# A change to a kernel

A Trainium2 kernel in raw Bass. Each change is traced through the code before it is run; then its result is given, and at the end why.

## The inputs

From the reference program:

~~~python
D_MODEL = 1024
BATCH = 1
SEQ = 512
DEPTH = 1
CTX_LEN = 256
GRID_W = 64
D_MIX = D_MODEL
HEAD_DIM = 64
ATT_HEADS = 8
ATT_KV_HEADS = 2
GQA_GROUP = ATT_HEADS // ATT_KV_HEADS
D_ATT = ATT_HEADS * HEAD_DIM
D_ATT_KV = ATT_KV_HEADS * HEAD_DIM
ATT_SCALE = HEAD_DIM ** -0.5
ROPE_THETA = 10000.0
ROPE_PAIRS = HEAD_DIM // 4
Q_BLOCK = 128
RWKV_HEADS = 8
RWKV_HEAD = 64
D_RWKV = RWKV_HEADS * RWKV_HEAD
D_DECAY_LORA = 64
D_AAA_LORA = 64
D_GATE_LORA = 128
D_RWKV_IN = 3 * D_RWKV + D_DECAY_LORA + D_AAA_LORA + D_GATE_LORA
D_IN = D_ATT + 2 * D_ATT_KV + D_RWKV_IN
ATT_CUTS = (D_ATT, D_ATT + D_ATT_KV, D_ATT + 2 * D_ATT_KV)
RWKV_CUTS = (D_RWKV, 2 * D_RWKV, 3 * D_RWKV, 3 * D_RWKV + D_DECAY_LORA,
             3 * D_RWKV + D_DECAY_LORA + D_AAA_LORA)
N_EXPERTS = 16
CAPACITY_FACTOR = 2
D_EXPERT = D_MODEL
N_MOD = 6
LN_EPS = 1e-5
RMS_EPS = 1e-6
GN_EPS = 64e-5
L2_EPS = 1e-12
ALPHA = (2.0 * DEPTH) ** 0.25
BETA = (8.0 * DEPTH) ** -0.25
DEPTH_2 = 2
N_HEADS_DIL = 6
def setup_inputs(seed=0):
    out = dict(first_inputs(seed))
    for name, value in second_inputs(seed + 1).items():
        if name != "x":
            out[name + "_2"] = value
    return out
def setup_inputs(seed=0):
    import zlib
    import numpy as np
    out = dict(_drawn_inputs(seed))
    spreads = {}
    factors = {'q_gain': 8.0,
     'k_gain': 8.0,
     'decay_up': 8.0,
     'lnx_g': 4.031,
     'lnx_b': 8.0,
     'diff_subln_gain_2': 4.851}
    for name, (base, spread) in spreads.items():
        noise = np.random.default_rng([zlib.crc32(name.encode()), seed]).standard_normal(out[name].shape)
        drawn = base * np.exp(spread * noise) if base else spread * noise
        out[name] = __import__('jax').numpy.asarray(drawn.astype(out[name].dtype))
    for name, factor in factors.items():
        out[name] = (out[name] * factor).astype(out[name].dtype)
    return out
~~~

## The kernel

This version passes the check below. Parts that the changes do not touch are left out, as marked.

~~~python
from contextlib import ExitStack
import math
import numpy as np
import concourse.bass as bass
from concourse import mybir
F32 = mybir.dt.float32
F32R = mybir.dt.float32r
ALU = mybir.AluOpType
ACT = mybir.ActivationFunctionType
AX = mybir.AxisListType
P = 128
D = 1024
KD = D // P
T, TC = 512, 256
NT, NTC = T // P, TC // P
# ... lines 16 to 19 left out
NE, CAP = 16, 64
# ... lines 21 to 78 left out
    def past(self, *key):
        lane, n = self.known.get(key, ("pe", 0))
        assert not self.final or key in self.known, key
        return self.sems[lane], n
class Lane:
    def __init__(self, name, engine, sem, marks):
        self.name, self.engine, self.sem, self.marks = name, engine, sem, marks
        self.wait_ge = engine.wait_ge
        self.n = 0
    def did(self, ins, *key):
        self.n += 1
        if key:
            self.marks.now[key] = (self.name, self.n)
# ... lines 92 to 95 left out
def build(nc, a, out, known, final, upto, debug):
    ctx = ExitStack()
    marks = Marks(known, final)
    with ctx:
# ... lines 100 to 105 left out
        arena = ctx.enter_context(nc.sbuf_tensor("arena", [P, ARENA - RING_WORDS], F32))
        twins = {}
        def parts_of(name, off, words):
            if name not in twins:
                twins[name] = nc.alloc_sbuf_tensor_at(name, [P, words], F32R, offset=arena_at + 4 * off)
            t = twins[name]
            def view(at, *shape):
                assert off <= at and at + int(np.prod(shape)) <= off + words
                return shaped(t[:, at - off:at - off + int(np.prod(shape))], shape)
            return view
        banks = ctx.enter_context(nc.psum_tensor("banks", [P, 8, 512], F32))
# ... lines 117 to 122 left out
        def region(off, *shape):
            n = int(np.prod(shape))
            if off < RING_WORDS:
                assert off + n <= RING_WORDS, (off, shape)
                return shaped(ring[:, off:off + n], shape)
            assert off + n <= ARENA, (off, shape)
            return shaped(arena[:, off - RING_WORDS:off - RING_WORDS + n], shape)
        ring_r = parts_of("ring_r", 0, RING_WORDS)
# ... lines 131 to 151 left out
        past = marks.past
        V, S, TE, G = nc.vector, nc.scalar, nc.tensor, nc.gpsimd
        views = {"final_x": None}
        def program(l_):
# ... lines 156 to 219 left out
            def split(l, name, v, unit, depth):
# ... lines 221 to 226 left out
                    l.did(S.activation(hi, x_, ACT.Copy).then_inc(l.sem, 1), name, "hi", v)
                else:
                    l.wait_ge(*past(name, "hi", v))
                    l.did(V.tensor_tensor(lo, x_, hi, ALU.subtract).then_inc(l.sem, 1), name, "lo", v)
            def three(view, parts, start=True, stop=True):
# ... lines 232 to 234 left out
                return [("m", view, x_, y_, start and i == 0, stop and i == len(ms) - 1) for i, (x_, y_) in enumerate(ms)]
            def products(name, groups, act_extra=None, dve_extra=None, pool_fn=None, units=(), depth=2, fence=True, before=None, presplit=0, begun=None):
# ... lines 237 to 240 left out
                def f_pe(l):
                    for i, g in enumerate(groups):
                        if g is None:
                            continue
                        if i >= 8:
                            l.wait_ge(*past(name, "read", i - 8 if groups[i - 8] else i - 16))
# ... lines 247 to 259 left out
                        for j, m in enumerate(ms):
# ... lines 261 to 273 left out
                        if "behind" in g:
                            g["behind"](l)
                def reader(who):
                    def f(l):
# ... lines 278 to 280 left out
                        for i, g in enumerate(groups):
# ... lines 282 to 291 left out
                                g["read"](l, banks[:, i % 8, :])
                                l.name_last(name, "read", i)
                            if who == "dve" and "then" in g:
                                g["then"](l)
                        extra = act_extra if who == "act" else dve_extra
                        if extra:
# ... lines 298 to 308 stand in the diff
                def read(l, bank):
                    if l is act:
                        l.did(S.activation(dst, view(bank), ACT.Copy).then_inc(l.sem, 1))
                    else:
                        l.did(V.tensor_copy(dst, view(bank)).then_inc(l.sem, 1))
                return read
            def acc(view, pairs):
                n = len(pairs)
                return [("m", view, x, y, i == 0, i == n - 1) for i, (x, y) in enumerate(pairs)]
# ... lines 318 to 330 left out
            def norm_stage(name, src, dst, tiles, need, affine=None, into=None):
# ... lines 332 to 335 left out
                def f_dve(l):
# ... lines 337 to 349 left out
                    for i in range(tiles):
                        l.did(V.tensor_scalar(dst(i), src(i), mv[:, i, 0:1], rs[:, i:i + 1], ALU.subtract, ALU.mult).then_inc(l.sem, 1))
# ... lines 352 to 484 left out
            mods = Mods("mods1", list(enumerate(first_mods)), *front_mod)
# ... lines 486 to 541 left out
            in_mix_r, in_hT_r = parts_of("mix_r", mixT_at, KD * T), parts_of("in_hT_r", w_in_hT, KD * NALL)
            m.at += -m.at % 8
            in_r = parts_of("in_r", m.at, KD * TC + 4096)
# ... lines 545 to 551 left out
            groups, units = [], []
# ... lines 553 to 559 left out
            for c0 in (0, 256, 512):
                u, hi, lo, n = unit(c0, 256)
                for t in range(NTA if c0 == 512 else NT):
                    dst = qkv[:, t, c0:c0 + 256] if t < NT else kvc[:, t - NT, :]
                    groups.append({"loads": [n], "unit": u, "by": "act", "read": copy_out(dst, lambda b: b[:, 0:256]),
                                   "mms": three(lambda b: b[:, 0:256], [
                                       (h_parts(k, t * P, (t + 1) * P), (hi[:, k, :], lo[:, k, :])) for k in range(KD)])})
            groups, whole = groups[8:], groups[:8]
            groups[4]["after"] = [("h", "ctx_lo", 3)]
            for i in range(4):
                groups[i]["after"] = [("h", "read", 1, i)]
            for j in range(NRW):
                u, hi, lo, n = unit(768 + j * P, P)
                for t0, t1, o in ((0, T, 1), (T, NALL, 3)):
# ... lines 574 to 578 left out
                    groups.append({"loads": [n], "unit": u, "by": "act", "read": read,
                                   "mms": three(lambda b, n=t1 - t0: b[:, 0:n], [
                                       ((hi[:, k, :], lo[:, k, :]), h_parts(k, t0, t1)) for k in range(KD)])})
                groups[-1]["then"] = lambda l, j=j: shift(l, j)
# ... lines 583 to 595 left out
            def w_lo(l, u):
                x_, lo, hi, _ = units[u]
                l.wait_ge(*past("w_in", "hi", u))
                l.did(V.tensor_tensor(lo, x_, hi, ALU.subtract).then_inc(l.sem, 1), "w_in", "lo", u)
# ... lines 600 to 679 left out
            def h_dve(l):
# ... lines 681 to 689 left out
                for k in range(KD):
# ... lines 691 to 694 left out
                    l.did(V.tensor_tensor(h_lo[:, k, lat], hT[:, k, lat], h_hi_of(k, 0, T), ALU.subtract).then_inc(l.sem, 1), "h", "lo", k)
# ... lines 696 to 698 left out
                for c in range(4):
# ... lines 700 to 705 left out
                    l.did(V.tensor_tensor(h_lo[:, ks, ctxs], hT[:, ks, ctxs], ctx_hi[:, ks, :], ALU.subtract).then_inc(l.sem, 1), "h", "ctx_lo", c)
# ... lines 707 to 711 left out
            products("w_in", groups, units=units, fence=False, presplit=3)
            pass
            def attention(name, pairs, width, score, val, dst, scale, bufs, bias=None, lam=None, need=(), mid=None, pool_fn=None,
# ... lines 715 to 725 left out
                groups = lambda k: range((2 * n_key[steps[k][1]] + 3) // 4)
# ... lines 727 to 732 left out
                for k in range(N):
                    for g in groups(k):
# ... lines 735 to 742 left out
                def scores(l, k, which=(0, 1)):
# ... lines 744 to 751 left out
                    both = [[(sc_view(u, s, width(units[u][1]))[:, c:c + n], q, kk)
                             for s, pieces in enumerate(score(*units[u])) for q, kk, c, n in pieces]
# ... lines 754 to 764 left out
                            l.did(ins.then_inc(l.sem, 1), name, "S", 2 * k + v)
# ... lines 766 to 771 left out
                def f_pe(l):
                    if not prior:
                        first_scores(l)
                    def unread(k):
                        b, c = tb_of[k, 0]
                        if nset == 1:
                            return
                        if c >= 3:
                            l.wait_ge(*past(name, "T", *by_cnt[c - 3]))
                        elif prior and k == 0:
                            prior["turn"](l)
                        for i in range(3):
                            TE.matmul(banks[:, b, 0:P], ident, ident, start=True, stop=True)
# ... lines 785 to 790 left out
                    def turn(k):
                        unread(k)
# ... lines 793 to 796 left out
                        for g in groups(k):
# ... lines 798 to 800 left out
                            for m, (v, j) in enumerate(tiles(k)[4 * g:4 * g + 4]):
                                ins = TE.transpose(banks[:, b, m * P:(m + 1) * P], sb(2 * k + v)[:, j * P:(j + 1) * P], ident)
                            l.did(ins.then_inc(l.sem, 1), name, "turned", k, g)
                    def values(k):
# ... lines 805 to 809 left out
                        for g in groups(k):
# ... lines 811 to 818 left out
                    for k in range(N + 2):
# ... lines 820 to 835 left out
                        if 2 <= k <= N:
                            unread(k - 1)
# ... lines 838 to 847 left out
                def f_dve(l):
# ... lines 849 to 869 left out
                    if bias is None:
                        for k in range(N + 1):
# ... lines 872 to 876 left out
                            if k < N:
                                for u in (2 * k, 2 * k + 1):
                                    l.wait_ge(*past(name, "S", u))
                                    if u >= NB:
                                        l.wait_ge(*past(name, "turned", (u - NB) // 2, groups((u - NB) // 2)[-1]))
# ... lines 882 to 884 left out
                    for u in range(2 * N + lag):
                        if u < 2 * N:
# ... lines 887 to 889 left out
                            if u >= NB:
                                k = (u - NB) // 2
                                l.wait_ge(*past(name, "turned", k, groups(k)[-1]))
# ... lines 893 to 914 left out
                def f_act(l):
# ... lines 916 to 928 left out
                    def evac(k):
                        for g in groups(k):
# ... lines 931 to 937 left out
                                               banks[:, tb_of[k, g][0], 0:m * P], ACT.Copy).then_inc(l.sem, 1), name, "T", k, g)
# ... lines 939 to 973 left out
            def part_two():
# ... lines 975 to 993 left out
                def qk_dve(l):
# ... lines 995 to 1027 left out
                    for t in range(NT):
# ... lines 1029 to 1038 left out
                        l.did(V.tensor_tensor(t1, r1, r2, ALU.subtract).then_inc(l.sem, 1))
# ... lines 1040 to 1057 left out
                def turn_qk(first_scores):
                    def f_pe(l):
# ... lines 1060 to 1068 left out
                        for p in range(4):
# ... lines 1070 to 1073 left out
                            for t in range(NT):
                                for e, h in enumerate(PAIRED[p]):
# ... lines 1076 to 1135 left out
            def part_three():
# ... lines 1137 to 1347 left out
                def over_act(l, ts, ready, name):
                    l.wait_ge(*ready)
                    l.did(S.activation(sq[:, :, ts], sq[:, :, ts], ACT.Ln).then_inc(l.sem, 1))
                    l.wait_ge(*l.own())
                    l.did(S.activation(sq[:, :, ts], sq[:, :, ts], ACT.Exp, scale=-0.5).then_inc(l.sem, 1), ro, name)
                def kkn_scaled(l, ts, ready):
                    l.wait_ge(*ready)
                    l.did(V.tensor_tensor(kkn[:, :, ts], kkn[:, :, ts], sq[:, :, ts], ALU.mult).then_inc(l.sem, 1), "kkn", ts.start)
# ... lines 1356 to 1431 left out
                D_ = lambda n: base.at + n * D
# ... lines 1433 to 1469 left out
                def mean_dve(l, t):
# ... lines 1471 to 1475 left out
                    l.did(V.tensor_tensor(heads8(ytm[:, t, :]), heads8(ytm[:, t, :]), over8(mu8[:, t, :]), ALU.subtract).then_inc(l.sem, 1),
# ... lines 1477 to 1507 left out
                def step(n):
# ... lines 1509 to 1512 left out
                    def step_pe(l):
                        def own_products(d):
# ... lines 1515 to 1521 left out
                            for j in range(4):
                                for h, hs in enumerate(halves64):
# ... lines 1524 to 1526 left out
                        def gram(q):
# ... lines 1528 to 1537 left out
                            for e in range(2):
                                for h, hs in enumerate(halves64):
# ... lines 1540 to 1616 left out
                        def for_w(k, d):
# ... lines 1618 to 1623 left out
                            for q in range(4 * d, 4 * d + 4):
                                if k:
                                    TE.matmul(banks[:, d, js(q)], RA(k, d)[:, q % 4, 0:P], state[:, d, q % 4, :], start=True, stop=False)
                                for h, hs in enumerate(halves64):
# ... lines 1628 to 1630 left out
                        def for_u(k, d):
# ... lines 1632 to 1636 left out
                            for q in range(4 * d, 4 * d + 4):
                                for h, hs in enumerate(halves64):
# ... lines 1639 to 1641 left out
                        def for_y(k, d):
# ... lines 1643 to 1646 left out
                            for q in range(4 * d, 4 * d + 4):
                                TE.matmul(banks[:, d, js(q)], RA(k, d)[:, q % 4, P:256], state[:, d, q % 4, :], start=True, stop=False)
                                for h, hs in enumerate(halves64):
# ... lines 1650 to 2053 left out
            def part_four():
                D_ = lambda n: base.at + n * D
                x1, g1, b1 = views["ln1"]
                xh_at, gt_at, xin_at, g1_at, hid_at = D_(4), D_(8), D_(12), D_(20), D_(24)
                tmpx = region(D_(15) + 64, 512)
                sm = Stack(hid_at + 3 * D)
                rw, rwm = sm.take(KD, NE), sm.take(KD, NE)
                slots = sm.take(CAP)
                crow = sm.take(NE)
# ... lines 2063 to 2071 left out
                aff = stats[:, 120:184].rearrange("p (t e) -> p t e", e=NE)
                rank = stats[:, 184:248].rearrange("p (t e) -> p t e", e=NE)
# ... lines 2074 to 2077 left out
                xh_r, mix_r = parts_of("xh_r", xh_at, NT * D), parts_of("mix_r", mixT_at, KD * T)
                xh_hi, xh_lo = mix_r(mixT_at, NT, D), xh_r(xh_at, NT, D)
                g1_r, gt_r = parts_of("g1_r", g1_at, NT * NE * CAP), parts_of("gt_r", gt_at, NE // 2 * T)
                G1, GT = g1_r(g1_at, NT, NE * CAP), gt_r(gt_at, NE // 2, T)
                G1_f = G1.bitcast(F32)
                aff_r = parts_of("aff_r", hid_at + 5 * D, 2 * NT * NE)(hid_at + 5 * D, NT, NE // 2, 2, 2)
# ... lines 2084 to 2090 left out
                def out_pe(l):
# ... lines 2092 to 2112 left out
                    def logits(t):
                        l.wait_ge(*past(wt, "xhT", t))
                        o = banks[:, 2, t * NE:(t + 1) * NE]
# ... lines 2116 to 2145 left out
                    for k in range(KD):
                        ins = TE.matmul(banks[0:1, 6, 0:NE], modcol[:, 24 + k, 0:1], rw[:, k, :], start=(k == 0), stop=(k == KD - 1))
# ... lines 2148 to 2153 left out
                    def unread(count):
                        for i in range(count):
                            TE.matmul(banks[:, 3, :], ident, ident.unsqueeze(1).to_broadcast([P, 4, P]), start=True, stop=True)
# ... lines 2157 to 2162 left out
                    unread(1)
# ... lines 2164 to 2166 left out
                    unread(1)
                    turn(3)
                    logits(0)
                    unread(1)
                    unread_half()
                    logits(3)
                    unread(2)
                    l.wait_ge(*past(wt, "aff"))
                    for t in range(NT):
                        ins = TE.transpose(banks[0:NE, 1, t * P:(t + 1) * P], aff[:, t, :], ident)
                    l.did(ins.then_inc(l.sem, 1), wt, "affT")
                    for r in range(CAP // 8):
                        l.wait_ge(*past(wt, "round", r))
                        unread(2)
                    l.wait_ge(*past(wt, "rank_rows"))
                    for t in range(NT):
                        ins = TE.transpose(banks[:, 2, t * NE:(t + 1) * NE], work[0:NE, 0, t * P:(t + 1) * P], ident[0:NE, 0:NE])
                    l.did(ins.then_inc(l.sem, 1), wt, "rank_cols")
                    unread(3)
                def out_act(l):
# ... lines 2187 to 2214 left out
                    l.did(S.activation(crow[0:1, :], banks[0:1, 6, 0:NE], ACT.Copy).then_inc(l.sem, 1), wt, "crow")
# ... lines 2216 to 2229 left out
                def out_pool(l):
# ... lines 2231 to 2233 left out
                    for t in range(NT):
                        l.wait_ge(*past("xh_hi", t))
                        l.did(G.tensor_tensor(xh_lo[:, at_xh[t], :], xh[:, at_xh[t], :], xh_hi[:, t, :], ALU.subtract).then_inc(l.sem, 1), "xh_lo", t)
                def out_dve(l):
# ... lines 2238 to 2246 left out
                    def first_norm(t):
# ... lines 2248 to 2257 left out
                        l.did(V.scalar_tensor_tensor(out=x1[:, t, :], in0=x1[:, t, :], scalar=mv[:, 0, t, 0:1], in1=g1,
                                                     op0=ALU.subtract, op1=ALU.mult).then_inc(l.sem, 1))
# ... lines 2260 to 2267 left out
                        l.did(V.tensor_scalar(xh[:, at_xh[t], :], x1[:, t, :], mv[:, 1, t, 0:1], rs[:, 1, t:t + 1], ALU.subtract, ALU.mult)
# ... lines 2269 to 2287 left out
                    lg = banks[:, 2, 0:64].rearrange("p (t e) -> p t e", e=NE)
                    l.did(V.reduce_max(mx4, lg, axis=AX.X).then_inc(l.sem, 1))
                    l.wait_ge(*l.own())
                    l.did(V.tensor_tensor(aff, lg, mx4.unsqueeze(2).to_broadcast([P, NT, NE]), ALU.subtract).then_inc(l.sem, 1), wt, "shifted")
# ... lines 2292 to 2296 left out
                    l.did(V.tensor_tensor(aff, aff, sm4.unsqueeze(2).to_broadcast([P, NT, NE]), ALU.mult).then_inc(l.sem, 1), wt, "aff")
                    l.wait_ge(*past(wt, "affT"))
                    cur = banks[0:NE, 1, :]
                    for r in range(CAP // 8):
                        top = best[0:NE, 8 * r:8 * r + 8]
                        left = work[0:NE, r % 2, :]
# ... lines 2303 to 2307 left out
                    taken, count = work[0:NE, 0, :], work[0:NE, 1, :]
# ... lines 2309 to 2314 left out
                    l.did(V.tensor_copy(rank, banks[:, 2, 0:64].rearrange("p (t e) -> p t e", e=NE)).then_inc(l.sem, 1))
                    l.wait_ge(*l.own())
                    es = lambda ap: ap.rearrange("p (e c) -> p e c", c=CAP)
                    for h, (e0, n) in enumerate(((0, 4), (4, 4), (8, 8))):
# ... lines 2319 to 2326 left out
                xinT = region(xin_at, 2, KD, NE * CAP // 2)
                hb = Stack(hid_at, hid_at + 5 * D)
# ... lines 2329 to 2331 left out
                ytmp = region(g1_at, D)
                yhi_r, ylo_r = parts_of("yhi_r", g1_at + D, D), parts_of("ylo_r", g1_at + 2 * D, D)
                y_hi, y_lo = yhi_r(g1_at + D, D), ylo_r(g1_at + 2 * D, D)
                PAIRS = NE // 2
# ... lines 2336 to 2345 left out
                slot_at = [i * SLOT for i in range(RING)] + [mixT_at, xh_at, gt_at, xin_at + 4 * D]
# ... lines 2347 to 2351 left out
                slot_user[4] = slot_user[5] = (ex, "gathered", 23)
                for q in range(PAIRS + 1):
                    if q < PAIRS:
                        load_pair("gate", q)
                        load_pair("up", q)
                    if q:
# ... lines 2358 to 2366 stand in the diff
                    def gather(i):
                        k, part = i % 8, i // 8
                        cols, bank = ((slice(0, 256), banks[:, k, 0:256]), (slice(256, 512), banks[:, 4 + k % 4, 0:256]),
                                      (slice(512, 1024), banks[:, last_home[k], :]))[part]
                        if part == 1:
                            l.wait_ge(*past(ex, "xin", i - 4))
                        elif part == 2 and k < 2:
                            l.wait_ge(*past(ex, "GT", k))
# ... lines 2375 to 2387 left out
                    def gates():
# ... lines 2389 to 2391 left out
                        for q in range(PAIRS):
# ... lines 2393 to 2425 left out
                    def turn_hid(q):
                        l.wait_ge(*past(ex, "hid", q))
                        if q == PAIRS - 1:
# ... lines 2429 to 2431 left out
                        else:
                            l.wait_ge(*past(ex, "xin", 16))
                            l.wait_ge(*past(ex, "xin", 17))
                            l.wait_ge(*past(ex, "GT", 3))
# ... lines 2436 to 2444 left out
                    def scatter(q, part):
                        l.wait_ge(*past(ex, "y_lo", q))
                        for i in range(4 * part, 4 * part + 4):
# ... lines 2448 to 2450 left out
                            bank, ts, v = banks[:, 4 + i % 4, :], slice(t * P, (t + 1) * P), slice(hf * 512, (hf + 1) * 512)
                            TE.matmul(bank, GT[:, q, ts], y_hi[:, v], start=True, stop=False)
                            ins = TE.matmul(bank, GT[:, q, ts], y_lo[:, v], start=False, stop=True)
                            l.did(ins.then_inc(l.sem, 1), ex, "scattered", q, i)
                    def residual(i):
                        TE.matmul(banks[:, i, :], ident, x1[:, i // 2, i % 2 * 512:(i % 2 + 1) * 512], start=True, stop=False)
# ... lines 2457 to 2468 stand in the diff
                        scatter_end(q - 1, 1)
                        l.wait_ge(*past(ex, "hidT", q))
                        residual(4)
                        scatter_end(q, 0)
                        scatter_end(q, 1)
                        for i in (2, 3):
# ... lines 2475 to 2481 left out
                        for hf in range(2):
                            l.wait_ge(*past(ex, "ytmp", q, hf))
# ... lines 2484 to 2499 left out
                    for q in range(1, PAIRS + 1):
# ... lines 2501 to 2507 left out
                        elif q < PAIRS:
                            if q == 2:
                                l.wait_ge(*past(ex, "xin", 14))
                                l.wait_ge(*past(ex, "xin", 15))
                                l.wait_ge(*past(ex, "GT", 5))
# ... lines 2513 to 2517 left out
                        if q < PAIRS:
                            turn_hid(q - 1)
                            down(q - 1, (lambda kh: None if kh else turn_hid(PAIRS - 1)) if q == PAIRS - 1 else None)
                        else:
                            l.wait_ge(*past(ex, "read_gate", PAIRS - 1))
                            l.wait_ge(*past(ex, "read_up", PAIRS - 1))
                            l.wait_ge(*past(ex, "added", PAIRS - 3, 7))
                            for i in range(4):
                                residual(i)
                            for hf in range(2):
                                l.wait_ge(*past(ex, "ytmp", PAIRS - 2, hf))
# ... lines 2529 to 2546 left out
                def ex_act(l):
# ... lines 2548 to 2563 left out
                                               ACT.Copy).then_inc(l.sem, 1), ex, "hidT", q)
                    def down(q):
                        if q < PAIRS - 1:
                            turned_copy(q)
                        if q == PAIRS - 2:
                            turned_copy(q + 1)
# ... lines 2570 to 2579 stand in the diff
                            for i in (9, 11, 13, 15):
                                xin_read(l, i)
                        if q < PAIRS:
                            sig(q)
                        if q == 1:
                            xin_read(l, 17)
                        down(q - 1)
                def ex_dve(l):
# ... lines 2588 to 2604 left out
                    def out(q):
                        if q == 0:
                            l.wait_ge(*past(ex, "slots_turned", 7))
                            l.wait_ge(*past(ex, "gate"))
                        if q == PAIRS - 1:
                            l.wait_ge(*l.own())
                        for hf in range(2):
                            v = slice(hf * 512, (hf + 1) * 512)
# ... lines 2613 to 2622 stand in the diff
                            t, v = i // 2, slice(i % 2 * 512, (i % 2 + 1) * 512)
                            l.wait_ge(*past(ex, "scattered", q, i))
                            l.did(V.tensor_tensor(x1[:, t, v], banks[:, 4 + i % 4, :], x1[:, t, v], ALU.add).then_inc(l.sem, 1),
                                  ex, "added", q, i)
                    for i in range(0, 8, 2):
                        xin_read(l, i)
                    l.wait_ge(*past(ex, "aff_hi"))
                    l.did(V.tensor_tensor(aff_r[:, :, :, 1, :], aff_q, aff_r[:, :, :, 0, :], ALU.subtract).then_inc(l.sem, 1), ex, "aff_lo")
                    gated(0)
                    upped(0)
                    def slots_copy(q):
                        l.wait_ge(*past(ex, "slots_turned", q))
                        l.did(V.tensor_copy(GT[:, q, :], banks[:, slots_home[q], :]).then_inc(l.sem, 1), ex, "GT", q)
                    for q in range(1, PAIRS + 1):
                        if 2 <= q < PAIRS:
# ... lines 2638 to 2660 left out
                        elif q < PAIRS:
# ... lines 2662 to 2667 left out
            def part_five():
# ... lines 2669 to 2685 left out
                small("open", [(first_gain, gains[0, 0, :].unsqueeze(0).to_broadcast([P, D])),
                               (grows[0:96, :], gains.rearrange("l n (k p) -> (l n k) p", p=P)),
                               (grows[96:98, 0:64], a["diff_subln_gain_2"]), (grows[96:98, 64:128], a["diff_subln_gain_2"])],
                      when=[("experts", "up", NE // 2 - 1, 1)])
                small("second", [(ones2, a["k_ones2"]), (sbk, a["k_sb"]),
                                 (lamp, a["diff_lambda_2"].rearrange("l a n -> (l a n)").unsqueeze(0).to_broadcast([P, 256]))],
                      when=[("freed", "down", NE // 2 - 1, 1, e) for e in range(2)])
# ... lines 2693 to 2703 left out
                def lam_difference(l):
                    l.wait_ge(*past("lam_exp"))
                    l.did(V.tensor_tensor(lam[:, 4:6], lv[:, :, 1], lv[:, :, 0], ALU.subtract).then_inc(l.sem, 1))
# ... lines 2707 to 2711 left out
                ffn_r = parts_of("ffn_r", ytmp_at, ARENA - ytmp_at)
                mix_r, h_r = parts_of("mix_r", mixT_at, KD * T), parts_of("h_r", hT_at, KD * T)
                ytmp = rest.take(2, D)
# ... lines 2715 to 2731 left out
                def between(name, coef, key, last=False, done=None, ahead=None):
                    ybank = lambda t: banks[:, 2 * t:2 * t + 2, :].rearrange("p a b -> p (a b)")
                    root = 1.0 / math.sqrt(D)
                    def f_act(l):
# ... lines 2736 to 2748 left out
                                                   ACT.Copy).then_inc(l.sem, 1), name, "hi", t, hf)
                        if done:
                            l.did(S.activation(lam[:, 7:8], eps[:, 0:1], ACT.Sqrt).then_inc(l.sem, 1))
                            if ahead:
                                nxt, (w_, lo, hi, n), _ = ahead
                                l.wait_ge(*past(done, "turned"))
                                l.wait_ge(ring_full[n[0] % RING], n[1])
                                l.did(S.activation(hi, w_, ACT.Copy).then_inc(l.sem, 1), nxt, "hi", 0)
# ... lines 2757 to 2777 left out
                    def f_dve(l):
                        def add(t):
# ... lines 2780 to 2782 left out
                            l.did(V.scalar_tensor_tensor(out=ytmp[:, t % 2, :], in0=ybank(t), scalar=ss[:, t:t + 1], in1=grow,
                                                         op0=ALU.mult, op1=ALU.mult).then_inc(l.sem, 1))
                            l.wait_ge(*l.own())
                            l.did(V.tensor_tensor(x[:, t, :], x[:, t, :], ytmp[:, t % 2, :], ALU.add).then_inc(l.sem, 1), name, "x", t)
# ... lines 2787 to 2792 left out
                        def evac(t):
                            for hf in range(2):
                                l.wait_ge(*past(name, "hi", t, hf))
                                ks, ts = slice(4 * hf, 4 * hf + 4), slice(t * P, (t + 1) * P)
                                l.did(V.tensor_tensor(hT_lo[:, ks, ts], four(banks[:, 2 * t + hf, :]), hT_hi[:, ks, ts],
                                                      ALU.subtract).then_inc(l.sem, 1), name, "lo", t)
# ... lines 2799 to 2820 left out
                    def f_pe(l):
                        if last:
                            return
                        for t in range(2 if done else 0, NT):
                            if t == NT - 1:
                                first_half(l, ahead[0], ahead[2], name)
                            turn_x(l, name, t)
                    def f_pool(l):
                        nxt, (w_, lo, hi, n), _ = ahead
                        l.wait_ge(*past(nxt, "hi", 0))
                        l.did(G.tensor_tensor(lo, w_, hi, ALU.subtract).then_inc(l.sem, 1), nxt, "lo", 0)
                    stage(name, fence=done is None, act=f_act, dve=f_dve, pe=f_pe, pool=f_pool if ahead else None)
                def opening(ahead):
                    name, ex, q = "open", "experts", NE // 2 - 1
                    nxt, (w_, w_lo, w_hi, w_n), w_groups = ahead
                    g2, b2 = views["ln2"]
                    bst = stats[:, 0:48].rearrange("p (t b c) -> p t b c", b=2, c=6)
                    mv = stats[:, 80:88].rearrange("p (t b) -> p t b", b=2)
                    sd, rs = stats[:, 100:104], stats[:, 110:114]
                    def f_pe(l):
                        views["end"]()
                        def unread(t, count):
# ... lines 2843 to 2853 stand in the diff
                            l.did(S.activation(rs[:, t:t + 1], sd[:, t:t + 1], ACT.Sqrt).then_inc(l.sem, 1), name, "sd", t)
                        def of_x(t):
                            l.wait_ge(*past(name, "x", t))
                            l.did(S.activation(region(body - D, D), x[:, t, :], ACT.Square, scale=1.0 / math.sqrt(D), accum_out=ss[:, 4 + t:5 + t])
                                  .then_inc(l.sem, 1))
                            l.wait_ge(*l.own())
# ... lines 2860 to 2865 left out
                                                   ACT.Copy).then_inc(l.sem, 1), name, "hi", t, hf)
# ... lines 2867 to 2875 left out
                        l.wait_ge(*past(ex, "scattered", q, 7))
                        l.wait_ge(ring_full[w_n[0] % RING], w_n[1])
                        l.did(S.activation(w_hi, w_, ACT.Copy).then_inc(l.sem, 1), nxt, "hi", 0)
# ... lines 2879 to 2887 left out
                    def f_dve(l):
                        def moments(t):
                            for hf in range(2):
                                l.wait_ge(*past(ex, "scattered", q, 2 * t + hf))
# ... lines 2892 to 2896 left out
                            l.did(V.scalar_tensor_tensor(out=x[:, t, :], in0=banks[:, 2 * t:2 * t + 2, :].rearrange("p a b -> p (a b)"),
                                                         scalar=mv[:, t, 0:1], in1=g2, op0=ALU.subtract, op1=ALU.mult).then_inc(l.sem, 1),
                                  name, "lifted", t)
# ... lines 2900 to 2911 left out
                        def evac(t):
                            for hf in range(2):
                                l.wait_ge(*past(name, "hi", t, hf))
                                ks, ts = slice(4 * hf, 4 * hf + 4), slice(t * P, (t + 1) * P)
                                l.did(V.tensor_tensor(hT_lo[:, ks, ts], four(banks[:, 2 * t + hf, :]), hT_hi[:, ks, ts],
                                                      ALU.subtract).then_inc(l.sem, 1), name, "lo", t)
# ... lines 2918 to 2935 left out
                    def f_pool(l):
                        for e in range(2):
                            l.wait_ge(*past("freed", "down", q, 1, e))
                        for i, coef in enumerate((1.0, 0.5)):
                            l.did(G.memset(eps[:, i:i + 1], NORM_EPS / coef ** 2).then_inc(l.sem, 1), name, "eps")
                        l.wait_ge(*past(nxt, "hi", 0))
                        l.did(G.tensor_tensor(w_lo, w_, w_hi, ALU.subtract).then_inc(l.sem, 1), nxt, "lo", 0)
                    stage(name, fence=False, pe=f_pe, act=f_act, dve=f_dve, pool=f_pool)
                def ffn(l_, f_, early, behind, hooks=None):
# ... lines 2945 to 2947 left out
                    hid_at = free.at
                    hid = free.take(NF, T)
                    hid_r = parts_of("hid_r", hid_at, NF * T)
                    hid_lo = hid_r(hid_at, NF, T)
# ... lines 2952 to 2956 left out
                    gt_at = mixT_at + KD * T
                    two_r, tail_r = parts_of("two_r", gt_at, 2 * D), parts_of("tail_r", t_at[0], 3 * 2048)
# ... lines 2959 to 2963 left out
                    C_, D_, A_, B_ = ((n0 + i) % RING for i in range(4))
# ... lines 2965 to 3003 left out
                    s4 = lambda v: region(gt_at + 1024 * (v % 2), 4, P)
                    def operand(v, name):
# ... lines 3006 to 3013 left out
                        at_ = gt_at + 1024 * e
                        return region(at_, 4, P), parts(at_, 4, P), parts(at_ + 512, 4, P)
                    low, top = slice(0, T // 2), slice(T // 2, T)
                    half_of = lambda k4, ts: (hT_hi[:, 4 * k4:4 * k4 + 4, ts], hT_lo[:, 4 * k4:4 * k4 + 4, ts])
# ... lines 3018 to 3020 left out
                    diff["T1"] = region(hid_at + 20 * T, 4, T // 2)
# ... lines 3022 to 3025 left out
                    b12 = region(hid_at + 18 * T, 2, 4, P)
                    def diff_dve(l, d):
                        l.wait_ge(*past(sx, "B12"))
                        if d == "T3":
                            ins = V.tensor_tensor(by_tile(diff["T3"]), in_bank(1), b12, ALU.subtract)
                        elif d == "T1":
                            l.did(V.tensor_tensor(by_tile(diff["T1"]), b12, by_tile(B11[0]), ALU.subtract).then_inc(l.sem, 1))
                            l.wait_ge(*l.own())
                            ins = V.tensor_tensor(diff["T1"], diff["T1"], B11[1], ALU.subtract)
                        else:
                            l.wait_ge(*past(sx, "T1"))
                            ins = V.tensor_tensor(by_tile(diff["T2"]), in_bank(1), by_tile(diff["T1"]), ALU.subtract)
                        l.did(ins.then_inc(l.sem, 1), sx, d)
                    def last_diff_dve(l):
                        l.wait_ge(*past(sx, "T2"))
                        l.did(V.tensor_tensor(diff["T4"], B21[0], diff["T2"], ALU.subtract).then_inc(l.sem, 1))
# ... lines 3042 to 3047 left out
                        l.did(S.activation(dparts[d][0], diff[d], ACT.Copy).then_inc(l.sem, 1), sx, "hi", d)
                    def diff_lo(l, d):
# ... lines 3050 to 3052 left out
                        l.did(V.tensor_tensor(dparts[d][1], diff[d], dparts[d][0], ALU.subtract).then_inc(l.sem, 1), sx, "lo", d)
# ... lines 3054 to 3058 left out
                    def sum_dve(l, v, name):
# ... lines 3060 to 3066 left out
                        elif name == "S3":
                            l.wait_ge(*past(sx, "S1", v))
                            ins = V.tensor_tensor(raw(v, 1, 0), raw(v, 0, 0), raw(v, 1, 0), ALU.subtract)
                        elif name == "S2":
                            l.wait_ge(*past(sx, "S1", v))
                            ins = V.tensor_tensor(s2, s1, raw(v, 0, 0), ALU.subtract)
                        else:
                            l.wait_ge(*past(sx, "S2", v))
                            ins = V.tensor_tensor(s4(v), raw(v, 0, 1), s2, ALU.subtract)
# ... lines 3076 to 3086 left out
                        l.did(S.activation(hi, x_, ACT.Copy).then_inc(l.sem, 1), sx, "hi", v, name)
                    def lo_dve(l, v, name):
# ... lines 3089 to 3094 left out
                        l.did(V.tensor_tensor(lo, x_, hi, ALU.subtract).then_inc(l.sem, 1), sx, "lo", v, name)
# ... lines 3096 to 3116 left out
                    def then1(l):
                        l.wait_ge(*past(sx, "whole_hi"))
                        l.did(V.tensor_tensor(whole[1], whole[0], whole[2], ALU.subtract).then_inc(l.sem, 1), sx, "whole_lo")
# ... lines 3120 to 3151 left out
                    for u in range(pairs):
# ... lines 3153 to 3156 left out
                        h_his.append(hid_r(hid_at + 6 * T, 2, T) if u == pairs - 1 else parts(gt_at + u % 2 * 2 * T, 2, T))
# ... lines 3158 to 3198 left out
                    tail768 = lambda v: region(hid_at + (2 + 2 * (v // 2)) * T + T // 2, 768)
# ... lines 3200 to 3293 left out
                    def down_pe(l):
                        def tile(u, t):
                            _, w_lo, w_hi, n = w_units[u]
                            for c in range(2):
                                f, ts = 2 * u + c, slice(t * P, (t + 1) * P)
                                for hf in range(2):
                                    ns = slice(hf * 512, (hf + 1) * 512)
                                    h_hi, h_lo = h_his[u][:, c, ts], hid_lo[:, f, ts]
# ... lines 3302 to 3323 left out
                        for t in range(NT):
                            if behind and t == NT - 1:
                                turn_x(l, behind, 0)
                            tile(pairs - 2, t)
                            if behind and t == NT - 1:
                                turn_x(l, behind, 1)
# ... lines 3330 to 3333 left out
                def mixer(l_, early, behind):
# ... lines 3335 to 3350 left out
                    fm = {c * P: i for i, c in enumerate([0, 1, 2, 3, 4, 5, 9, 10, 11, 12, 15, 16, 17, 18, 19, 20])}
# ... lines 3352 to 3359 left out
                    for u, (c0, width) in enumerate(unit_cols):
# ... lines 3361 to 3371 left out
                    for c0 in sorted(list(fm) + list(tm)):
# ... lines 3373 to 3388 left out
                        else:
                            width, v0 = tm[c0]
                            for t in range(NT):
                                ts = slice(t * P, (t + 1) * P)
                                gs.append({"by": halves(len(gs)), "loads": [n], "unit": u,
                                           "read": copy_out(vt[:, t, v0:v0 + width], lambda b, width=width: b[:, 0:width]),
                                           "mms": three(lambda b, width=width: b[:, 0:width],
                                                        [((hT_hi[:, k, ts], hT_lo[:, k, ts]), (hi[:, k, :], lo[:, k, :]))
# ... lines 3397 to 3491 left out
                    gs[28]["behind"] = dil_scores
# ... lines 3493 to 3626 left out
                    def tile(u, t):
                        _, w_lo, w_hi, n = w_units[u]
                        ts = slice(t * P, (t + 1) * P)
                        for k in (2 * u, 2 * u + 1):
                            for hf in range(2):
                                ns = slice(hf * 512, (hf + 1) * 512)
                                bank = banks[:, 2 * t + hf, :]
                                TE.matmul(bank, mix_hi[:, k, ts], w_hi[:, k % 2, ns], start=(k == 0), stop=False)
                                TE.matmul(bank, mix_hi[:, k, ts], w_lo[:, k % 2, ns], start=False, stop=False)
                                ins = TE.matmul(bank, mix_lo[:, k, ts], w_hi[:, k % 2, ns], start=False, stop=(k == KD - 1))
                        return ins
                    stage(nb, fence=False, pe=st_pe, act=st_act, dve=st_dve)
                    def out_pe(l):
# ... lines 3640 to 3651 left out
                        for t in range(NT):
                            if t == NT - 1:
                                turn_x(l, behind, 0)
                            tile(2, t)
                            if t == NT - 1:
                                turn_x(l, behind, 1)
# ... lines 3658 to 3742 left out
~~~

## The check

Each version is built for the chip and then run in the instruction-level simulator with its race detector on. The run must end, and the outputs must be finite and agree with the reference within bounds. A version can fail by a data race, a semaphore race, a deadlock, NaN or inf, wrong values, a read of memory that it has not written, or a refusal by the build. The simulator fills memory that was never written with NaN and refuses most reads of bytes that still belong to an earlier tile.

## Change 1, to the kernel above

~~~diff
--- before.py
+++ after.py
@@ -298,11 +298,11 @@
                             extra(l)
                     return f
                 stage(name, fence=fence, pe=f_pe, act=reader("act"), dve=reader("dve"), pool=pool_fn)
-            def first_half(l, name, groups, behind):
+            def first_half(l, name, groups, behind, at=0):
                 for t in (0, 1):
                     l.wait_ge(*past(behind, "lo", t))
                 l.wait_ge(*past(name, "lo", 0))
-                for i, g in enumerate(groups):
+                for i, g in enumerate(groups, at):
                     for m in g["mms"]:
                         TE.matmul(m[1](banks[:, i, :])[:, 0:T // 2], m[2], m[3][:, 0:T // 2], start=m[4], stop=m[5])
             def copy_out(dst, view=lambda b: b):
@@ -2358,9 +2358,7 @@
                         load_pair("down", q - 1)
                     if q == 4:
                         small("ln2", [(g2, a["ln2_g"].to_broadcast([P, D])), (b2, a["ln2_b"].to_broadcast([P, D]))])
-                y_hi_end = parts_of("yhi_end_r", hid_at, D)(hid_at, D)
-                y_lo_end = parts_of("ylo_end_r", hid_at + 2 * D, D)(hid_at + 2 * D, D)
-                y_of = lambda q: (y_hi_end, y_lo_end) if q == PAIRS - 1 else (y_hi, y_lo)
+                GT_end = GT.bitcast(F32)
                 last_home = (4, 5, 0, 1, 2, 3, 4, 5)
                 slots_home = (4, 5, 6, 7, 0, 1, 4, 5)
                 def ex_pe(l):
@@ -2457,12 +2455,14 @@
                     def scatter_end(q, i):
                         t, hf = i // 2, i % 2
                         ts, v = slice(t * P, (t + 1) * P), slice(hf * 512, (hf + 1) * 512)
-                        hi, lo = y_of(q)
+                        if q == PAIRS - 1:
+                            l.wait_ge(*past(ex, "ytmp", q, hf))
+                            l.did(TE.matmul(banks[:, i, :], GT_end[:, q, ts], ytmp[:, v], start=False, stop=True).then_inc(l.sem, 1),
+                                  ex, "scattered", q, i)
+                            return
                         l.wait_ge(*past(ex, "y_lo", q))
-                        TE.matmul(banks[:, i, :], GT[:, q, ts], hi[:, v], start=False, stop=False)
-                        ins = TE.matmul(banks[:, i, :], GT[:, q, ts], lo[:, v], start=False, stop=(q == PAIRS - 1))
-                        if q == PAIRS - 1:
-                            l.did(ins.then_inc(l.sem, 1), ex, "scattered", q, i)
+                        TE.matmul(banks[:, i, :], GT[:, q, ts], y_hi[:, v], start=False, stop=False)
+                        TE.matmul(banks[:, i, :], GT[:, q, ts], y_lo[:, v], start=False, stop=False)
                     def end():
                         q = PAIRS - 1
                         scatter_end(q - 1, 0)
@@ -2570,10 +2570,10 @@
                         if q == 0:
                             for i in (19, 21, 23):
                                 xin_read(l, i)
-                        for hf in range(2):
+                        for hf in range(2 if q < PAIRS - 1 else 0):
                             v = slice(hf * 512, (hf + 1) * 512)
                             l.wait_ge(*past(ex, "ytmp", q, hf))
-                            l.did(S.activation(y_of(q)[0][:, v], ytmp[:, v], ACT.Copy).then_inc(l.sem, 1), ex, "y_hi", q, hf)
+                            l.did(S.activation(y_hi[:, v], ytmp[:, v], ACT.Copy).then_inc(l.sem, 1), ex, "y_hi", q, hf)
                     sig(0)
                     for q in range(1, PAIRS + 1):
                         if q == 1:
@@ -2613,10 +2613,12 @@
                             l.wait_ge(*past(ex, "downed", q, hf))
                             l.did(V.scalar_tensor_tensor(out=ytmp[:, v], in0=banks[:, 6 + hf, :], scalar=gate[:, q:q + 1], in1=gt2[:, v],
                                                          op0=ALU.mult, op1=ALU.mult).then_inc(l.sem, 1), ex, "ytmp", q, hf)
+                        if q == PAIRS - 1:
+                            return
                         for hf in range(2):
                             v = slice(hf * 512, (hf + 1) * 512)
                             l.wait_ge(*past(ex, "y_hi", q, hf))
-                            l.did(V.tensor_tensor(y_of(q)[1][:, v], ytmp[:, v], y_of(q)[0][:, v], ALU.subtract).then_inc(l.sem, 1))
+                            l.did(V.tensor_tensor(y_lo[:, v], ytmp[:, v], y_hi[:, v], ALU.subtract).then_inc(l.sem, 1))
                         l.name_last(ex, "y_lo", q)
                     def added(q):
                         for i in range(8):
@@ -2843,11 +2845,13 @@
                             for i in range(count):
                                 TE.matmul(banks[:, 2 * t, :], ident, ident.unsqueeze(1).to_broadcast([P, 4, P]), start=True, stop=True)
                         for t in range(NT):
-                            l.wait_ge(*past(name, "lifted", t))
-                            unread(t, 3 if t == 0 else 4)
-                            if t == NT - 1:
-                                first_half(l, nxt, w_groups, name)
+                            if t < NT - 1:
+                                l.wait_ge(*past(name, "lifted", t))
+                                unread(t, (3, 4, 3)[t])
+                            else:
+                                first_half(l, nxt, w_groups[:1], name)
                             turn_x(l, name, t)
+                        first_half(l, nxt, w_groups[1:], name, 1)
                     def f_act(l):
                         def root(t):
                             l.wait_ge(*past(name, "var", t))
~~~

### Trace

1. The hunks in order.
 - `first_half` gains `at=0`, and its bank index comes from `enumerate(groups, at)`.
 - `y_hi_end`, `y_lo_end` and `y_of` go away; `GT_end = GT.bitcast(F32)` appears.
 - `scatter_end` for q = 7 waits on `"ytmp", 7, hf` and issues one fp32 matmul from `GT_end` and `ytmp`; q < 7 uses `y_hi`/`y_lo`.
 - ACT `down(7)` loses its two waits and two copies; keys `y_hi, 7, *` vanish.
 - DVE `out(7)` returns after the two `ytmp` writes; key `y_lo, 7` vanishes.
 - `opening` PE: t = 0, 1, 2 wait on `lifted` and run 3, 4, 3 dummy matmuls. t = 3 runs group 0, then `turn_x(3)`; the remaining groups follow on banks 1 and up.

2. Is the new matmul legal and complete? `GT` is an F32R view, and the same cast is already used as `G1_f = G1.bitcast(F32)`. `ytmp = region(g1_at, D)` is plain F32. For hf = 1, `v` is 512:1024, so the moving operand is [128, 512] and the output is exactly one 2 KiB bank. The stationary operand is [128, 128]. Both operands are fp32, the same kind as `residual`, which multiplies `ident` by a 512-wide slice of `x1`. Shape and dtype close.

3. Does the accumulation group stay whole? Take i = 0. `residual(0)` starts the group with `start=True, stop=False`, `scatter_end(6, 0)` adds two products with `start=False`, and `scatter_end(7, 0)` adds one with `start=False, stop=True`. No new start flag clears the bits. The sum formerly received GT·hi + GT·lo, and now receives GT·ytmp directly. The Trainium skill says a matmul without `first_mm` accumulates where the bit is set, whatever instruction set it. The value is the same one at fp32 precision.

4. Who writes `ytmp` before the PE reads it? DVE `out(7)` writes half hf and marks `"ytmp", q, hf`; the PE waits on that key for hf = i % 2. i = 0 waits half 0, i = 1 half 1, i = 7 half 1. Each read covers only the half it waited for. Closed.

5. Who writes `GT[:, 7, :]`? `slots_copy` is a DVE function marking `"GT", q`. The old wait on `y_lo, 7` was a later count on the DVE semaphore; `ytmp, 7, hf` is a slightly earlier one. `out(0)` already waits for `slots_turned, 7`. The call of `slots_copy(7)` is not printed, but the printed bank homes are shared with the down, gate and scatter work of the early pairs, which places it before `out(7)`. Besides, `y_lo, 7` and `ytmp, 7` are separated only by the subtractions inside `out(7)`, so a `GT` copy cannot fall between them.

6. Can `out(7)` overwrite `ytmp` too early? Readers of the q = 6 contents are the ACT copy and the DVE subtraction. DVE waits `y_hi, 6, hf` before each subtraction, and `out(7)` begins with `l.wait_ge(*l.own())`, which covers the subtraction. The PE reads `ytmp` only for q = 7. Closed.

7. Does the loss of ACT waits let ACT run ahead? After `down(7)` ACT goes into `opening`. `root(t)` waits `var`, `of_x(t)` waits `x, t`, and the weight copy waits `scattered, 7, 7`. None of these printed steps leans on `y_hi, 7`. ACT work in `hidT` remains marked and `end` waits `hidT, q`. A fault through the removed keys would need a waiter; none is printed.

8. Is `ytmp` overwritten while the PE still reads it? The PE now reads it until scattered 7. `moments(t)` waits only scattered 2t and 2t+1, so `lifted 0` can come while scattered 2 to 7 are pending, and ACT's square into `region(body - D, D)` while scattered 6 and 7 are pending. Whether `body - D` touches `g1_at` = D_(20) depends on a line left out. The transposed parts are written only after `turn_x`, which the PE issues after `views["end"]()`. The weight hi copy waits scattered 7. The DMA loads of "open" hang on `up, 7, 1`, before `out(7)` writes, so they already had to avoid `ytmp`. Unprinted addresses remain, `body` among them.

9. Are the first-half banks right? `w_groups[:1]` with at = 0 gives bank 0, and `w_groups[1:]` with at = 1 gives banks 1 and up (banks 1, 2, 3 if there are four groups), as before. `first_half` waits `lo, 0` and `lo, 1` of the opening. `evac(0)` reads banks 0 and 1, `evac(1)` reads 2 and 3, so those banks are free at both calls. `between` also calls it before `turn_x(3)` with no wait for t = 2's evacuation, consistent with at most four groups. Nothing between the two calls touches banks 0 to 3, since `turn_x(3)` writes 6 and 7.

10. Is bank 6/7 safe without the `lifted, 3` wait? DVE's `lifted` reads banks 6 and 7. `turn_x(3)` transposes `xs`, which is made from x, whose key `x, 3` is marked later on the same DVE semaphore than `lifted, 3`; its own wait is in an unprinted helper, which also serves `between` with no separate wait. Bank 0 does not depend on `lifted, 3`.

11. Can the new order hang? PE waits `lo, 0`, `lo, 1` and `nxt lo 0` before `turn_x(3)`, exactly as before, only earlier by the lost `lifted, 3` wait. `nxt lo 0` follows from ACT's copy, which needs scattered 7, already issued. Moving the groups after the first behind `turn_x(3)` lets the transposes come sooner and adds no wait on them. The second call repeats waits that are already met. The dummy matmuls write bank 2t after `lifted, t` and before `turn_x(t)`, unchanged apart from count.

12. Weighing: the riskiest new access is the PE reading `ytmp` at D_(20) in the last scatter. Its producer side is closed by `l.wait_ge(*past(ex, "ytmp", q, hf))`; its overwrite side is open through the unprinted `body` and the opening's other unprinted addresses. The printed lines show no fault, so a pass is forecast, with a race on that region as the alternative.

Verdict before the run: it passes the check (chance of passing: 80 in 100).

### Result

The version passed the check. It also gave the right result on a Trainium2 chip.

## Why change 1 passed

A near version read memory that it had not written, or went out of bounds:

~~~text
RuntimeError: Attempt to read data for sbuf tensor arena (id: 7) accessed memory that's potentially conflicting with
  - gt_r_143 (line 110, 
~~~

From that version to this one:

~~~diff
--- before.py
+++ after.py
@@ -2359,5 +2359,5 @@
                     if q == 4:
                         small("ln2", [(g2, a["ln2_g"].to_broadcast([P, D])), (b2, a["ln2_b"].to_broadcast([P, D]))])
-                GT_end = region(gt_at, NE // 2, T)
+                GT_end = GT.bitcast(F32)
                 last_home = (4, 5, 0, 1, 2, 3, 4, 5)
                 slots_home = (4, 5, 6, 7, 0, 1, 4, 5)
~~~

The easiest place to break was the first operand of the new fp32 matmul, `GT_end[:, q, ts]`. `slots_copy` writes those bytes as `GT[:, q, :]`, where `GT` is a view of `gt_r`, a tensor that `parts_of` allocates over the arena's addresses. `GT_end = GT.bitcast(F32)` changes only the dtype and stays on that tensor, so the read comes under the name that wrote. The near version differed in this one line, `region(gt_at, NE // 2, T)`, which returns a view of `arena`. Its message refuses a read for tensor `arena` as conflicting with `gt_r_143`: the same bytes, last held by the other name. The simulator's rule, for most reads, is that an overlaid address must be read through the tensor that wrote it. It comes from the message and the code. What the near version would do on a chip: not run.

The other operand needs no cast. `ytmp = region(g1_at, D)` is written by DVE and read by PE under the same region view, after `l.wait_ge(*past(ex, "ytmp", q, hf))`. The sum stays whole because `residual(i)` opens each bank with `start=True` and the later products use `start=False`.

The trace in hindsight. The forecast was right. Step 2 decided it but closed the cast on dtype, shape and the precedent `G1_f`; it never asked under which tensor name the bytes are read, which is what the near version failed on, and step 12 named `ytmp` as riskiest instead. Steps 3, 4 and 6 hold on recount. Guesses or left-out lines: step 5 (the call of `slots_copy(7)`), step 8 (`body` and the other unprinted addresses), step 9 ("four groups"), step 10 (the mark of `x, 3` and the wait in `turn_x`). The pass shows that none of these raised a fault in the checked run; it does not supply their lines.

To carry over. When a change adds a read of bytes that another tensor overlays, check that the new view derives from the tensor that wrote them: a bitcast of that view keeps the name, a fresh view of the underlying arena does not.
